# A change to a kernel

A Trainium2 kernel in raw Bass. Each change is traced through the code before it is run; then its result is given, and at the end why.

## The inputs

From the reference program:

~~~python
D_MODEL = 2048
BATCH = 1
SEQ = 256
DEPTH = 2
HEAD_DIM = 128
D_MIX = D_MODEL
N_HEADS_A = 10
N_HEADS_B = 6
N_HEADS_C = 8
N_HEADS_D = 8
IDX_HEADS = 16
IDX_DIM = 64
TOPK_MAX = 256
DILATED = ((128, 1), (512, 4), (2048, 16))
BLOCK = 128
ROPE_THETA = 10000.0
EPS = 1e-6
A_Q = N_HEADS_A * HEAD_DIM
IDX_Q = IDX_HEADS * IDX_DIM
B_W = N_HEADS_B * HEAD_DIM
C_W = N_HEADS_C * HEAD_DIM
D_W = N_HEADS_D * HEAD_DIM
SPLIT0 = (A_Q, HEAD_DIM, HEAD_DIM, IDX_Q, IDX_DIM, IDX_HEADS, B_W, B_W, B_W, D_MIX)
SPLIT1 = (C_W, C_W, C_W, D_W, D_W, D_W, N_HEADS_D, D_MIX)
IN0 = sum(SPLIT0)
IN1 = sum(SPLIT1)
F32 = jnp.float32
DEPTH_2 = 1
MIX_WIDTH = D_MODEL
NSA_HEADS = 8
NSA_KV_HEADS = 2
HEAD_DIM_2 = MIX_WIDTH // 2 // NSA_HEADS
NSA_WIDTH = NSA_HEADS * HEAD_DIM_2
GQA_GROUP = NSA_HEADS // NSA_KV_HEADS
KV_WIDTH = NSA_KV_HEADS * HEAD_DIM_2
ROPE_DIM = HEAD_DIM_2 // 4
ROPE_THETA_2 = 500000.0
CMP_LEN = 32
CMP_STRIDE = 16
CMP_HIDDEN = 2 * HEAD_DIM_2
SEL_LEN = 64
N_GATES = 3
def setup_inputs(seed=0):
    out = dict(first_inputs(seed))
    for name, value in second_inputs(seed + 1).items():
        if name != "x":
            out[name + "_2"] = value
    return out
def setup_inputs(seed=0):
    import zlib
    import numpy as np
    out = dict(_drawn_inputs(seed))
    spreads = {}
    factors = {'norm0': 3.512,
     'norm1': 4.839,
     'ff1_pre_g_2': 4.094,
     'ff1_post_g_2': 5.879,
     'mix_pre_g_2': 3.349,
     'mix_post_g_2': 13.265,
     'cmp_pos_k_2': 6.599,
     'nsa_gate_b_2': 46.309,
     'rg_b_a_2': 54.633,
     'rg_b_i_2': 40.988,
     'attn_out_g_2': 26.37,
     'rec_out_g_2': 26.669,
     'ff2_pre_g_2': 22.841,
     'ff2_post_g_2': 36.728,
     'ple_pre_g_2': 34.367,
     'ple_post_g_2': 25.248,
     'cmp_pos_v_2': 5.906,
     'conv_b_2': 4.946}
    for name, (base, spread) in spreads.items():
        noise = np.random.default_rng([zlib.crc32(name.encode()), seed]).standard_normal(out[name].shape)
        drawn = base * np.exp(spread * noise) if base else spread * noise
        out[name] = __import__('jax').numpy.asarray(drawn.astype(out[name].dtype))
    for name, factor in factors.items():
        out[name] = (out[name] * factor).astype(out[name].dtype)
    return out
~~~

## The kernel

This version passes the check below. Parts that the changes do not touch are left out, as marked.

~~~python
from contextlib import ExitStack
import numpy as np
import concourse.bass as bass
from concourse import mybir
F32 = mybir.dt.float32
F32R = mybir.dt.float32r
I32 = mybir.dt.int32
ACT = mybir.ActivationFunctionType
ALU = mybir.AluOpType
AX_X = mybir.AxisListType.X
P = 128
SEQ = 256
# ... lines 13 to 15 left out
BW = 512
UC = 4
UNIT = UC * BW
RAW = 4
PARTS = 2
DFF = 5632
FB = DFF // BW
HD = 128
# ... lines 24 to 45 left out
        both = np.stack([np.cos(ang), np.sin(ang)], 1).astype(np.float32)
# ... lines 47 to 65 left out
def build(nc, t):
    blocks, units_of, block_of = [], {}, {}
    def plan(w, c0, widths, chunks=KC):
        first = len(blocks)
# ... lines 70 to 72 left out
        return first
    def plan_other(units):
        return in_turn([(None, 0, 0, [None] * units)])
    def in_turn(several, turns=None):
        first = len(blocks)
        blocks.extend((None,) + b for b in several)
        if turns is None:
            turns = [n for n, b in enumerate(several) for _ in b[3]]
        for n in turns:
            b = first + n
            units_of.setdefault(b, []).append(len(block_of))
            block_of[len(block_of)] = (b, len(units_of[b]) - 1)
        for b in range(first, len(blocks)):
            blocks[b] = (units_of[b][0],) + blocks[b][1:]
        return first
    def out_blocks(w):
        k = [(c, UC) for c in range(0, KC, UC)]
        first = in_turn([(w, 0, BW, k), (w, BW, BW, k)], [0, 1] * 4)
        plan(w, 2 * BW, [BW] * 2)
        return first
# ... lines 93 to 123 left out
    PLE_GATE = plan(t["w_ple_gate_2"], 0, [BW] * 4)
    PROJ_LAST = plan(t["w_ple_proj_2"], 3 * BW, [BW], 2)
    KEPT = {PROJ_AT_FF: 0, PROJ_AT_FF + 1: 1, PROJ_AT_MIX: 2}
    N_UNITS = len(block_of)
# ... lines 128 to 135 stand in the diff
    pair_of, drains_before, drains = {}, {}, [0, 0]
    for b in range(len(blocks)):
        if b not in (FF1, FF2):
            beside_compressions = MIX_TOGETHER < b < MIX_Q and b not in CMP
# ... lines 140 to 142 left out
    turned_before, gained_before, n_turned, n_gained = {}, {}, 0, 0
    for name, steps, normed in (("n0", 8, True), ("y0", 8, False), ("n1", 8, True), ("y1", 8, False),
                                ("ff1", 8, True), ("h1", 2 * FB, False), ("mix", 8, True), ("attn", 4, True), ("p", 2, False),
                                ("ff2", 8, True), ("h2", 2 * FB, False), ("ple", 8, True)):
        turned_before[name], gained_before[name] = n_turned, n_gained
        n_turned += steps
        n_gained += steps if normed else 0
    with ExitStack() as ctx:
# ... lines 151 to 155 left out
        with nc.sbuf_tensor("w_lo", [P, RAW, UNIT], F32R) as w_lo:
            pass
        raw = sb("raw", [P, RAW, UNIT])
        w_hi = sb("w_hi", [P, RAW, UNIT], F32R)
# ... lines 160 to 172 left out
        with ExitStack() as parts_space:
# ... lines 174 to 177 left out
            xs_third = parts_space.enter_context(nc.sbuf_tensor("xs_third", [P, 1, 4, P], F32R))
            parts_space.enter_context(nc.sbuf_tensor("up_to_fourth", [P, 1024], F32))
            xs_fourth = parts_space.enter_context(nc.sbuf_tensor("xs_fourth", [P, 1, 4, P], F32R))
            parts_space.enter_context(nc.sbuf_tensor("up_to_first", [P, 3072], F32))
            xs_first = parts_space.enter_context(nc.sbuf_tensor("xs_first", [P, 2, 4, P], F32R))
        z = sb("z", [P, 2 * W1 + 48])
        with nc.sbuf_tensor("work", [P, 4096], F32) as work:
            pass
        with nc.sbuf_tensor("value_parts", [P, 32, 2, 32], F32R) as value_parts:
            pass
        with nc.sbuf_tensor("xs_lo", [P, 4, 4, P], F32R) as xs_lo:
            pass
        with nc.sbuf_tensor("xs", [P, 4, 4, P], F32) as xs:
# ... lines 191 to 193 left out
        with nc.sbuf_tensor("key_parts", [P, 32, 2, 32], F32R) as key_parts:
# ... lines 195 to 197 left out
        with nc.sbuf_tensor("forget_rest", [P, NT, SEQ], F32) as forget_rest:
# ... lines 199 to 206 left out
        ps = ctx.enter_context(nc.psum_tensor("ps", [P, 8, BW], F32))
# ... lines 208 to 228 left out
        GAIN = {"n0": 0, "n1": 16, "ff1": 32, "mix": 48, "attn": 64, "rec": 72, "ff2": 80, "ple": 96}
# ... lines 230 to 237 left out
        xs_runs = [(0, 2, xs_first), (2, 3, xs_third), (3, 4, xs_fourth)][0:max(1, NS - 1)]
# ... lines 239 to 241 left out
        x_pairs = lambda x, c, tt: x[:].rearrange("p (q c) n -> p q c n", c=UC)[:, SUMMED[0]:SUMMED[-1] + 1:SUMMED[1] - SUMMED[0], c, tt * P:(tt + 1) * P]
# ... lines 243 to 292 left out
        raw_landed = [sem(f"raw_landed_{j}") for j in range(RAW)]
# ... lines 294 to 296 left out
        parts_used = sem("parts_used")
        drained = [sem("even_drained"), sem("odd_drained")]
        st_scaled, st_turned, st_gained, st_hi, st_done = (
# ... lines 300 to 319 left out
        ff_tanh, ff_silu, hid_ready, added = (sem(n) for n in ("ff_tanh", "ff_silu", "hid_ready", "added"))
        xs_made, xs_hi_ready, xs_ready = sem("x_sums_made"), sem("x_sums_hi"), sem("x_sums_ready")
# ... lines 322 to 324 left out
        shared_done, p1_copied, rest_summed, rest_done, gates_summed, ups_summed = (
# ... lines 326 to 373 left out
            if b >= PLE_GATE:
                return ple_gate[:, :, c0:c0 + width]
            return res[:, :, c0:c0 + width]
# ... lines 377 to 383 stand in the diff
            pairs = count // 2
            if pairs >= 3:
                with eng.Fori(0, pairs) as i:
                    for r in range(2):
                        body(i * 2 + r, i, r)
            else:
                for n in range(2 * pairs):
                    body(n, n // 2, n % 2)
            for n in range(2 * pairs, count):
# ... lines 393 to 401 left out
        def landed_part(tile, u, j):
            b, place = block_of[u] if isinstance(u, int) else (FF1, 0)
            chunk = blocks[b][4][place]
            if chunk is None:
# ... lines 406 to 439 left out
        def keys_kept(n):
            return n >= 2 and jobs[n][0] is jobs[n - 2][0] and jobs[n][2] == jobs[n - 2][2]
# ... lines 442 to 469 left out
        def _(sp):
            def load(u, j, dst, src, first=False):
                if not first:
                    sp.wait_ge(parts_used, u - (RAW - 1))
                sp.dma_start(dst, src).then_inc(raw_landed[j], 16)
            def slot(j, chunks, width):
                return raw[:, j, :].rearrange("p (k n) -> p k n", k=UC)[:, 0:chunks, 0:width]
            def load_block(b):
                u, w, c0, width, units = blocks[b]
                for g, (k0, n) in enumerate(units):
# ... lines 480 to 491 left out
                    j = (u + g) % RAW
                    load(u + g, j, slot(j, n, width),
                         w[k0 * P:(k0 + n) * P, c0:c0 + width].rearrange("(k p) n -> p k n", p=P), u < RAW)
            def load_units(u0, u1):
                for u in range(u0, u1):
                    b, place = block_of[u]
                    _, w, c0, width, units = blocks[b]
                    j = u % RAW
                    if b in CMP:
                        w1 = t[("cmp_k_w1", "cmp_v_w1")[CMP.index(b)]]
# ... lines 502 to 507 left out
            def load_run(b, count):
                u, w, c0, width, units = blocks[b]
                def body(n, i, r):
                    for j, (k0, m) in enumerate(units):
# ... lines 512 to 514 left out
            def load_ff(b, gate, up, down, then):
                u0 = first_unit[b]
                def gate_up(u, i):
                    for m, w in enumerate((gate, up)):
# ... lines 519 to 521 left out
                def gate_and_up(u, i):
                    for j in range(4):
                        for m, w in enumerate((gate, up)):
                            slot_no = (2 * j + m) % RAW
# ... lines 526 to 531 left out
                gate_up(u0, 0)
                then()
                with sp.Fori(0, FB - 1) as i:
                    gate_and_up(i * 12 + (u0 + 8), i + 1)
                    down4(i * 12 + (u0 + 16), i)
                down4(u0 + 12 * FB - 4, FB - 1)
# ... lines 538 to 561 left out
            sp.wait_ge(parts_used, end_unit[CMP[0]])
# ... lines 563 to 614 left out
        def _(pe):
            at = [0]
            def unit(u, j, k0, n, width, bank, first, last, x=(x_hi, x_lo), half=None, low=None, mid=None):
                hi = w_hi[:, j, :].rearrange("p (k n) -> p k n", k=UC)
                lo = w_lo[:, j, :].rearrange("p (k n) -> p k n", k=UC)
                by_part = isinstance(u, int) and u < 2
                for c in range(n) if half is None else range(half * n // 2, (half + 1) * n // 2):
                    if mid and c == 1:
                        mid()
                    if by_part and c < n - 1:
                        pe.wait_ge(first_lo_ready, u * (UC - 1) + c + 1)
                    elif isinstance(u, int) and u in HALVED:
                        if c == 0:
                            pe.wait_ge(half_parts_ready, HALVED.index(u) + 1)
                        elif c == n // 2:
                            pe.wait_ge(parts_ready, u + 1)
                    elif by_part or c == 0:
                        pe.wait_ge(parts_ready, u + 1)
                    for tt in range(NT):
                        o = ps[:, bank + tt, 0:width]
                        s = slice(tt * P, (tt + 1) * P)
                        nc.tensor.matmul(o, x[0][:, k0 + c, s], hi[:, c, 0:width], start=first and c == 0, stop=False)
                        nc.tensor.matmul(o, x[0][:, k0 + c, s], lo[:, c, 0:width], start=False, stop=False)
                        if low is None:
                            m = nc.tensor.matmul(o, x[1][:, k0 + c, s], hi[:, c, 0:width], start=False,
                                                 stop=last and c == n - 1)
                if low is not None:
                    low()
                    for c in range(n):
                        for tt in range(NT):
                            m = nc.tensor.matmul(ps[:, bank + tt, 0:width], x[1][:, k0 + c, tt * P:(tt + 1) * P],
                                                 hi[:, c, 0:width], start=False, stop=last and c == n - 1)
                if half != 0:
                    m.then_inc(parts_used, 1)
            def unit_by_tile(u, j, k0, n, width, bank, first, last, x=(x_hi, x_lo), before=None, mid=None, low=None,
# ... lines 650 to 670 left out
                m.then_inc(parts_used, 1)
# ... lines 672 to 707 left out
            def turn(name, s, chunks, r=None, gain=False):
# ... lines 709 to 712 left out
                elif not isinstance(k, int) or k >= 2:
                    pe.wait_ge(st_done, k - 1)
# ... lines 715 to 721 left out
            def staged(name, g, next_unit):
                pe.wait_ge(st_hi, turned_before[name] + 2 * g + 2)
                next_unit(g, lambda: pe.wait_ge(st_done, turned_before[name] + 2 * g + 2))
# ... lines 725 to 733 left out
            def tiled_first_block(name, src, ready, next_unit, others=()):
# ... lines 735 to 747 left out
                for g in range(4):
                    def before(tt):
                        if tt and g < 3:
                            turn_tile(2 * g + 2)
                        pe.wait_ge(st_hi, turned_before[name] + 2 * g + tt + 1)
                    def low(tt):
                        pe.wait_ge(st_done, turned_before[name] + 2 * g + tt + 1)
# ... lines 755 to 835 left out
            def turn_y(layer, g):
                zz, c0 = ((z0, G0), (z1, G1))[layer]
                last = 16 * layer + 16
# ... lines 839 to 842 left out
                elif g == 1:
                    pe.wait_ge(qk_copied, last)
                    pe.wait_ge(negated, last)
                elif g == 2:
                    pe.wait_ge(probs_copied, last)
                    pe.wait_ge(out_written, last)
                else:
                    pe.wait_ge(st_done, turned_before[f"y{layer}"] + 4)
# ... lines 851 to 856 left out
            def next_y(layer):
                place = block_of[at[0]][1]
                s = turned_before[f"y{layer}"] + 2 * (place + 1)
                pe.wait_ge(st_hi if place else st_done, s)
                advance(1, low=lambda: pe.wait_ge(st_done, s))
# ... lines 862 to 908 left out
            def heads(n0, n1):
                for n in range(n0, n1):
# ... lines 911 to 928 left out
                    if n > n0:
# ... lines 930 to 956 left out
            first_block("n0", of_res, lambda s: pe.wait_ge(x_landed[s // 2] if s else x_first_tile_landed, 16),
# ... lines 958 to 976 left out
            for g in range(4):
                pe.wait_ge(idx_copied, g + 1)
                for tt, keys in enumerate((P, SEQ)):
# ... lines 980 to 1015 left out
            def first_gate_unit(b):
                def unit_of(g, low, before=None, mid=None):
# ... lines 1018 to 1020 left out
                    if before:
# ... lines 1022 to 1029 left out
                        unit_by_tile(u, u % RAW, g * UC, UC, BW, 2, g == 0, g == 3, before=before, mid=mid,
                                     low=low)
                    else:
                        unit(u, u % RAW, g * UC, UC, BW, 2, g == 0, g == 3, low=low)
                return unit_of
            def feed_forward(b, no, hname):
                u0 = first_unit[b]
                h0 = no * FB
                a0 = added_before(no)
                def product(u, bank):
                    for j in range(4):
                        unit(u + j, j, j * UC, UC, BW, bank, j == 0, j == 3)
# ... lines 1042 to 1047 left out
                                                    ident[:])
                        m.then_inc(st_turned, 1)
                def three(bank, held, moving, start=False, stop=False):
                    x, w = held, moving
# ... lines 1052 to 1058 stand in the diff
                    xsum = lambda m: [xs_hi[q][:, m], xs_lo[:, q, m]]
                    of = lambda w, c: [t[:, c] for t in w]
                    sums = lambda m: [t[:, m] for t in (ws_hi, ws_lo)]
                    def plain(bank, w):
                        for c in (2, 3):
                            for tt in range(NT):
# ... lines 1065 to 1071 stand in the diff
                        between()
# ... lines 1073 to 1078 stand in the diff
                    pe.wait_ge(ws_ready, n * 2 + 2)
                    three(3, x(1, 1), sums(2), False, p == 3).then_inc(ws_used, 1)
                    if before_rest:
                        before_rest()
                    pe.wait_ge(parts_ready, u + 1)
                    three(6, x(0, 0), of(gate, 0), first, last)
                    three(2, x(1, 0), of(gate, 1), False, p == 3).then_inc(parts_used, 1)
                    pe.wait_ge(parts_ready, u + 2)
                    m = three(7, xsum(2), of(up, 0), first, last)
                    if last:
                        m.then_inc(shared_done, 1)
                    m = three(0, xsum(3), of(up, 1))
                    if p == 3:
                        pe.wait_ge(plain_ready, n * 2 + 2)
                        m = plain(0, up)
                    m.then_inc(parts_used, 1)
# ... lines 1095 to 1102 stand in the diff
                        if last and j == 3:
                            last()
                        unit(u + j, j, 0, UC, BW, down_bank(i, j), True, True, (h_hi, h_lo))
                def turn_last():
# ... lines 1107 to 1112 left out
                def down_last(u):
                    pe.wait_ge(st_done, turned_before[hname] + 2 * FB)
                    for j in range(4):
                        pe.wait_ge(added, 4 * (FB - 1) + a0 + j - 1)
                        if j < 3:
                            unit(u + j, j, 0, UC, BW, 4 + 2 * (j % 2), True, True)
                        else:
                            unit_by_tile(u + j, j, 0, UC, BW, 4 + 2 * (j % 2), True, True, signal=True)
                def between_halves(i):
                    turn_hidden(i)
# ... lines 1123 to 1145 stand in the diff
            last_and_first_block("ff1", of_res, lambda s: pe.wait_ge(res_gained, s // 2 + 1), first_gate_unit(FF1))
            feed_forward(FF1, 0, "h1")
            def updated(no):
                return lambda s: pe.wait_ge(res_updated, 8 * no + s + 1)
            tiled_first_block("mix", of_res, updated(0), next_by_tile)
            def until(u):
                while at[0] < u:
# ... lines 1153 to 1156 left out
                    m = CMP.index(b)
                    j = at[0] % RAW
# ... lines 1159 to 1161 left out
                    if at[0] in HALVED:
                        pe.wait_ge(half_parts_ready, HALVED.index(at[0]) + 1)
# ... lines 1164 to 1173 left out
                    i.then_inc(parts_used, 1)
# ... lines 1175 to 1187 left out
            pe.wait_ge(st_done, turned_before["mix"] + 8)
            pe.wait_ge(rotated, 4)
            for m, c0 in enumerate((ZKC, ZVC)):
# ... lines 1191 to 1250 left out
            pe.wait_ge(st_done, turned_before["attn"] + 2)
            advance(1)
            pe.wait_ge(st_done, turned_before["attn"] + 4)
# ... lines 1254 to 1259 left out
            pe.wait_ge(st_done, turned_before["p"] + 2)
# ... lines 1261 to 1264 left out
            def product_of_tile(u, x, tt):
                b, place = block_of[u]
                _, _, _, width, units = blocks[b]
                j = u % RAW
# ... lines 1269 to 1272 left out
                for c in range(n):
                    first, last = place + c == 0, place == len(units) - 1 and c == n - 1
                    nc.tensor.matmul(o, x[0][:, k0 + c, s], hi[:, c, 0:width], start=first, stop=False)
                    nc.tensor.matmul(o, x[0][:, k0 + c, s], lo[:, c, 0:width], start=False, stop=False)
                    m = nc.tensor.matmul(o, x[1][:, k0 + c, s], hi[:, c, 0:width], start=False, stop=last)
# ... lines 1278 to 1284 left out
            product_of_tile(gate, (x_hi, x_lo), 1).then_inc(parts_used, 1)
            product_of_tile(proj, (p_hi, p_lo), 1).then_inc(parts_used, 1)
        @block.scalar
        def _(act):
# ... lines 1289 to 1316 left out
            def splits(u, j0, n):
                for k in range(n):
                    split_hi(u + k, (j0 + k) % RAW)
# ... lines 1320 to 1322 left out
            def drain(b):
# ... lines 1324 to 1331 left out
                act.wait_ge(parts_used, end_unit[b])
# ... lines 1333 to 1413 left out
            def run(b, count, zz, c0):
                u = first_unit[b]
                def body(n, i, r):
                    splits(n * 4 + (u + 2), 2, 4)
                    pair = pair_of[b + r]
                    act.wait_ge(parts_used, n * 4 + (u + 4))
# ... lines 1420 to 1449 left out
            def hi_group(name, g, gain=True):
                for s in (2 * g, 2 * g + 1):
                    dst = x_hi[:, g * UC:(g + 1) * UC, (s % 2) * P:(s % 2 + 1) * P]
                    if gain:
                        act.wait_ge(st_gained, gained_before[name] + s + 1)
                        nc.scalar.activation(dst, gained[:, s % 2], ACT.Copy).then_inc(st_hi, 1)
                    else:
                        act.wait_ge(st_turned, turned_before[name] + s + 1)
# ... lines 1458 to 1517 left out
            def copy_qk(n):
# ... lines 1519 to 1524 left out
                turned = slice(0, SEQ if keys_kept(n) else 2 * SEQ)
                nc.scalar.activation(qkT[:, n % 2, turned], ps[:, 7, turned], ACT.Copy).then_inc(qk_copied, 1)
# ... lines 1527 to 1575 left out
            def heads(n0, n1):
                held, rest, flush = lagging(advance)
                for n in range(n0, n1):
# ... lines 1579 to 1612 left out
            def mixer_heads():
# ... lines 1614 to 1616 left out
                for n in range(32, 48):
# ... lines 1618 to 1620 left out
                    if n == 36:
                        act.wait_ge(made["rec_ready"], 1)
                        act.wait_ge(parts_used, first_unit[MIX_Q2] + 2)
# ... lines 1624 to 1639 left out
            def y_hi(layer, g):
                for tt in range(NT):
                    s = 2 * g + tt
                    act.wait_ge(st_turned, turned_before[f"y{layer}"] + s + 1)
# ... lines 1644 to 1650 left out
            first_block("n0", norm=res_norm(x_there))
# ... lines 1652 to 1706 left out
            def feed_forward(b, no, hname):
                u0 = first_unit[b]
                h0 = no * FB
                def hidden_hi(i, dst=h_hi, bank=6):
                    for s in range(2):
                        act.wait_ge(st_turned, i * 2 + (turned_before[hname] + s + 1))
                        nc.scalar.activation(dst[:, 0:UC, s * P:(s + 1) * P],
                                             ps[:, bank + s, :].rearrange("p (k n) -> p k n", k=UC),
                                             ACT.Copy).then_inc(st_hi, 1)
                def gate_tanhs(u, i):
                    act.wait_ge(parts_used, u + 4)
                    if not isinstance(i, int) or i or h0:
# ... lines 1719 to 1722 left out
                def pair_hi(u, j, n):
                    for m in range(2):
                        act.wait_ge(raw_landed[j + m], u * 4 + (16 - 4 * j))
                        nc.scalar.activation(w_hi[:, j + m, UNIT // 2:], raw[:, j + m, UNIT // 2:],
                                             ACT.Copy).then_inc(plain_hi_ready, 1)
                    nc.scalar.activation(w_hi[:, j, 0:UNIT // 2], raw[:, j, 0:UNIT // 2], ACT.Copy).then_inc(hi_ready, 1)
                    act.wait_ge(ws_made, n * 4 + 2)
                    nc.scalar.activation(ws_hi[:, 0:2], ws[:, 0:2], ACT.Copy).then_inc(ws_hi_ready, 1)
                    act.wait_ge(ws_made, n * 4 + 4)
# ... lines 1732 to 1765 stand in the diff
                u = at[0] - 16
                splits(u + 10, 2, 3)
                hidden_hi(FB - 1, x_hi, 2)
                split_next(u + 13)
                split_next(at[0] - 2)
                for j in range(3):
                    if j < 2:
                        split_next(at[0] - 1 + j)
                    act.wait_ge(added, added_before(no) + 4 * (FB - 1) + j + 1)
                    tail_sums([out2[:, tt, j * BW:(j + 1) * BW] for tt in range(NT)], j, 2.0)
                for tt in range(NT):
                    act.wait_ge(tail_added, 2 * no + tt + 1)
# ... lines 1778 to 1780 left out
            def updated_norm(no):
                return res_norm(lambda g: act.wait_ge(res_updated, 8 * no + 2 * g + 2))
# ... lines 1783 to 1871 left out
            for s in range(2):
                act.wait_ge(st_turned, turned_before["p"] + s + 1)
# ... lines 1874 to 1880 left out
            act.wait_ge(parts_used, end_unit[MIX_OUT + 3])
# ... lines 1882 to 1890 left out
            for tt in range(NT):
                if tt == 0:
                    act.wait_ge(made["last_gate_tile"], 1)
                else:
                    nc.scalar.preload_act_table(ACT.Tanh)
                    act.wait_ge(parts_used, end_unit[b])
# ... lines 1897 to 1902 left out
        def _(dve):
# ... lines 1904 to 1912 left out
            def split_lo(u, j):
                if isinstance(u, int) and u in HALVED:
                    dve.wait_ge(half_hi_ready, HALVED.index(u) + 1)
# ... lines 1916 to 1932 left out
            def splits(u, j0, n):
                for k in range(n):
                    split_lo(u + k, (j0 + k) % RAW)
            def drain(b):
                kind = drain_kind[b]
                done = lambda: dve.wait_ge(parts_used, end_unit[b])
# ... lines 1939 to 1994 left out
            def reciprocal_root(dst=None):
                norms[0] += 1
                dve.wait_ge(root_ready, norms[0])
                if dst is not None:
                    V.reciprocal(dst, root).then_inc(rstd_ready, 1)
# ... lines 2000 to 2004 left out
            def lo_group(name, g, gain=True, between=None):
                banks = [ps[:, 6 + tt, :].rearrange("p (k n) -> p k n", k=UC) for tt in range(NT)]
                if gain:
                    for tt in range(NT):
                        dve.wait_ge(st_turned, turned_before[name] + 2 * g + tt + 1)
                        if g:
                            dve.wait_ge(st_done, turned_before[name] + 2 * g - 1 + tt)
# ... lines 2012 to 2016 left out
                for tt in range(NT):
                    dve.wait_ge(st_hi, turned_before[name] + 2 * g + tt + 1)
                    c = (slice(None), slice(g * UC, (g + 1) * UC), slice(tt * P, (tt + 1) * P))
                    V.tensor_tensor(x_lo[c], gained[:, tt] if gain else banks[tt], x_hi[c].bitcast(F32),
                                    ALU.subtract).then_inc(st_done, 1)
# ... lines 2022 to 2037 left out
            def gain_tile(name, g, tt):
                s = 2 * g + tt
                dve.wait_ge(st_turned, turned_before[name] + s + 1)
                if g:
                    dve.wait_ge(st_done, turned_before[name] + s - 1)
# ... lines 2043 to 2045 left out
            def lo_tile(name, g, tt):
                dve.wait_ge(st_hi, turned_before[name] + 2 * g + tt + 1)
                c = (slice(None), slice(g * UC, (g + 1) * UC), slice(tt * P, (tt + 1) * P))
                V.tensor_tensor(x_lo[c], gained[:, tt], x_hi[c].bitcast(F32), ALU.subtract).then_inc(st_done, 1)
            def tiled_first_block(name, update, norm, last, work_behind):
                first, second, third, fourth, fifth, sixth = work_behind
# ... lines 2052 to 2100 left out
            def rotate(zz, tt, c0, n, step, half, cos, sin, last=None):
# ... lines 2102 to 2112 left out
                else:
                    i.then_inc(last, 1)
# ... lines 2115 to 2152 left out
            def write_out(n):
# ... lines 2154 to 2164 left out
                for tt in range(NT):
                    if kind in ("selected", "window"):
                        dst = o_attn[:, tt, h * HD:(h + 1) * HD]
# ... lines 2168 to 2357 left out
            def y_lo(layer, g):
                for tt in range(NT):
                    s = 2 * g + tt
                    dve.wait_ge(st_hi, turned_before[f"y{layer}"] + s + 1)
                    c = (slice(None), slice(g * UC, (g + 1) * UC), slice(tt * P, (tt + 1) * P))
                    V.tensor_tensor(x_lo[c], ps[:, y_bank(layer, s), :].rearrange("p (k n) -> p k n", k=UC),
                                    x_hi[c].bitcast(F32), ALU.subtract).then_inc(st_done, 1)
            dve.wait_ge(cols_landed, 16)
            first_block("n0", norm=reciprocal_root)
# ... lines 2367 to 2484 left out
            def feed_forward(b, no, hname):
                u0 = first_unit[b]
                h0 = no * FB
                def hidden_lo(i, hi=h_hi, lo=h_lo, bank=6):
                    for s in range(2):
                        dve.wait_ge(st_hi, i * 2 + (turned_before[hname] + s + 1))
# ... lines 2491 to 2497 stand in the diff
                    xs_of = lambda m: xs[:, 0:NS, m]
                    step = [6 * no]
                    def done(ins):
                        step[0] += 1
                        ins.then_inc(xs_made, 1)
                        dve.wait_ge(xs_made, step[0])
                    V.tensor_tensor(xs_of(0), a[0, 1][0], a[1, 1][0], ALU.add)
                    V.tensor_tensor(xs_of(2), a[0, 0][0], a[0, 1][0], ALU.subtract)
                    done(V.tensor_tensor(low, a[0, 1][1], a[1, 1][1], ALU.add))
                    done(V.tensor_tensor(xs_of(0), xs_of(0), low, ALU.add))
                    V.tensor_tensor(xs_of(1), xs_of(0), a[0, 0][0], ALU.subtract)
                    done(V.tensor_tensor(low, a[0, 0][1], a[0, 1][1], ALU.subtract))
                    V.tensor_tensor(xs_of(2), xs_of(2), low, ALU.add)
                    done(V.tensor_tensor(xs_of(1), xs_of(1), a[0, 0][1], ALU.subtract))
                    done(V.tensor_tensor(xs_of(3), a[1, 0][0], xs_of(1), ALU.subtract))
                    done(V.tensor_tensor(xs_of(3), xs_of(3), a[1, 0][1], ALU.add))
                def x_sums_lo():
                    for k, (q0, q1, hi) in enumerate(xs_runs):
                        dve.wait_ge(xs_hi_ready, no * len(xs_runs) + k + 1)
                        V.tensor_tensor(xs_lo[:, q0:q1], xs[:, q0:q1], hi[:].bitcast(F32), ALU.subtract).then_inc(xs_ready, 1)
                def pair_plain_lo(j, n, halves=(0, 1)):
                    for m in halves:
                        dve.wait_ge(plain_hi_ready, n * 2 + (m + 1))
                        c = slice(UNIT // 2, UNIT)
                        V.tensor_tensor(w_lo[:, j + m, c], raw[:, j + m, c], w_hi[:, j + m, c].bitcast(F32),
                                        ALU.subtract).then_inc(plain_ready, 1)
                def pair_sums(j, n):
                    gate, up = (raw[:, j + m, 0:UNIT // 2].rearrange("p (k n) -> p k n", k=2) for m in (0, 1))
                    dve.wait_ge(plain_hi_ready, n * 2 + 2)
                    if not isinstance(n, int) or n:
                        dve.wait_ge(ws_used, n)
                    V.tensor_tensor(ws[:, 0], up[:, 0], gate[:, 0], ALU.subtract).then_inc(ws_made, 1)
                    dve.wait_ge(ws_made, n * 4 + 1)
                    V.tensor_tensor(ws[:, 1], up[:, 1], ws[:, 0], ALU.subtract).then_inc(ws_made, 1)
                    V.tensor_tensor(up[:, 0], up[:, 1], up[:, 0], ALU.subtract).then_inc(ws_made, 1)
                    dve.wait_ge(ws_made, n * 4 + 2)
                    V.tensor_tensor(ws[:, 2], gate[:, 1], ws[:, 1], ALU.subtract).then_inc(ws_made, 1)
                def pair_lo(u, j, n):
                    for m in range(2):
                        dve.wait_ge(hi_ready, u + (m + 1))
                        c = slice(0, UNIT // 2)
                        V.tensor_tensor(w_lo[:, j + m, c], raw[:, j + m, c], w_hi[:, j + m, c].bitcast(F32),
                                        ALU.subtract).then_inc(parts_ready, 1)
                def sums_lo(n):
                    dve.wait_ge(ws_made, n * 4 + 4)
                    for m, c in enumerate((slice(0, 2), slice(2, 3))):
                        dve.wait_ge(ws_hi_ready, n * 2 + (m + 1))
                        V.tensor_tensor(ws_lo[:, c], ws[:, c], ws_hi[:, c].bitcast(F32), ALU.subtract).then_inc(ws_ready, 1)
                def rests(i):
# ... lines 2547 to 2556 stand in the diff
                    c = i + (no * (FB - 1) + 1)
                    dve.wait_ge(parts_used, u + 8)
                    dve.wait_ge(rest_done, c)
# ... lines 2560 to 2565 left out
                    for tt in range(NT):
                        k = V.scalar_tensor_tensor(hid[:, tt], silu[:, tt], half_square[:, tt:tt + 1], up_rest[:, tt],
                                                   ALU.mult, ALU.mult)
                    k.then_inc(hid_ready, 1)
# ... lines 2570 to 2622 stand in the diff
                    pair_plain_lo(0, n)
                    down_added(u + 8, i, 2)
                    pair_sums(0, n)
                    sums_lo(n)
# ... lines 2627 to 2632 stand in the diff
                for j in range(4):
                    split_next(u + 10 + j)
                    down_added(u + 8, FB - 2, j)
                    if j == 2:
                        hidden_lo(FB - 1, x_hi, x_lo, 2)
                u = at[0] - 4
                dve.wait_ge(grow_landed, 32 * (no + 1))
                split_next(at[0] - 2)
                for j in range(3):
# ... lines 2642 to 2644 left out
                    dve.wait_ge(added, added_before(no) + 4 * (FB - 1) + j + 1)
                    if j < 2:
                        weighted(j)
                def last(tt):
                    if tt == 0:
                        dve.wait_ge(first_tile_done, 2 * no + 1)
                    else:
                        dve.wait_ge(parts_used, at[0])
# ... lines 2653 to 2659 left out
                def last_block(first):
                    def weigh(tt):
                        if tt:
                            dve.wait_ge(tail_added, 2 * no + 2)
                            link(weighted(3, (0 if first else 1,)))
                    return weigh
                return last, second_tile, (last_block(True), last_block(False))
            def nothing(tt=0):
                pass
            last, second_tile, last_block = feed_forward(FF1, 0, "h1")
# ... lines 2670 to 2673 left out
            tiled_first_block("mix", ff_update, reciprocal_root, last,
# ... lines 2675 to 2682 left out
            for m, pos in enumerate((POSK, POSV)):
# ... lines 2684 to 2705 left out
            for tap in range(4):
                for b in range(LB):
                    w = cols[:, CONV + 8 * tap + b:CONV + 8 * tap + b + 1]
                    src, dst = r_pad[:, b, tap:tap + SEQ], by_block(r1)[:, b, :]
                    if tap == 0:
                        i = V.tensor_scalar(dst, src, w, cols[:, CONVB + b:CONVB + b + 1], ALU.mult, ALU.add)
                    else:
                        i = V.scalar_tensor_tensor(dst, src, w, dst, ALU.mult, ALU.add)
# ... lines 2714 to 2772 left out
            def attention_gain(s):
                tt, g = s % 2, s // 2
                dve.wait_ge(st_turned, turned_before["attn"] + s + 1)
                if g:
                    dve.wait_ge(st_done, turned_before["attn"] + tt + 1)
# ... lines 2778 to 2787 left out
            for s in range(2):
                dve.wait_ge(st_hi, turned_before["p"] + s + 1)
                V.tensor_tensor(p_lo[:, :, s * P:(s + 1) * P],
                                ps[:, 6 + s, 0:2 * P].rearrange("p (k n) -> p k n", k=2),
                                p_hi[:, :, s * P:(s + 1) * P].bitcast(F32), ALU.subtract).then_inc(st_done, 1)
# ... lines 2793 to 2815 left out
            last, second_tile, last_block = feed_forward(FF2, 1, "h2")
# ... lines 2817 to 2825 left out
            def last_gated(tt):
                if tt == 0:
                    dve.wait_ge(first_tile_done, 4)
                else:
                    dve.wait_ge(parts_used, first_unit[b] + 1)
# ... lines 2831 to 2886 left out
~~~

## The check

Each version is built for the chip and then run in the instruction-level simulator with its race detector on. The run must end, and the outputs must be finite and agree with the reference within bounds. A version can fail by a data race, a semaphore race, a deadlock, NaN or inf, wrong values, a read of memory that it has not written, or a refusal by the build. The simulator fills memory that was never written with NaN and refuses most reads of bytes that still belong to an earlier tile.

## Change 1, to the kernel above

~~~diff
--- before.py
+++ after.py
@@ -128,8 +128,9 @@
     first_unit = [b[0] for b in blocks]
     TOGETHER = first_unit[MIX_TOGETHER]
     end_unit = [units_of[b][-1] + 1 for b in range(len(blocks))]
-    SUMMED = [0, 1, 2]
+    SUMMED, SUMMED_FIRST = [0, 1, 2, 3], [2, 3]
     NS = len(SUMMED)
+    NS_ALL = len(SUMMED_FIRST) + NS * (FB - 2)
     HALVED = sorted({first_unit[L1_REST] + 3, first_unit[L1_REST + 4] + 3, first_unit[L1_OUT + 1], first_unit[L1_OUT + 3],
                      first_unit[MIX_OUT + 3]} | set(range(TOGETHER, end_unit[CMP[0]] + 4))
                     | set(range(first_unit[MIX_Q2], first_unit[MIX_OUT])))
@@ -377,7 +378,11 @@
         def added_before(no):
             return no * 4 * FB + 2
         def down_bank(i, j):
-            return 4 + 2 * (j % 2 if isinstance(i, int) else (j + 1) % 2)
+            return 4 + 2 * (j % 2 if isinstance(i, int) and i >= FB - 2 else (j + 1) % 2)
+        def summed_of(i):
+            return SUMMED_FIRST if isinstance(i, int) and i == 0 else SUMMED
+        def sums_before(no, i):
+            return no * NS_ALL if isinstance(i, int) and i == 0 else i * NS + (len(SUMMED_FIRST) - NS + no * NS_ALL)
         def summed(b):
             return ps[:, 2 * pair_of[b]:2 * pair_of[b] + 2, 0:blocks[b][3]]
         def each(eng, count, body):
@@ -1052,7 +1057,7 @@
                     nc.tensor.matmul(ps[:, bank, :], x[0], w[0], start=start, stop=False)
                     nc.tensor.matmul(ps[:, bank, :], x[0], w[1], start=False, stop=False)
                     return nc.tensor.matmul(ps[:, bank, :], x[1], w[0], start=False, stop=stop)
-                def summed_pair(u, p, n, between=None, before_rest=None):
+                def summed_pair(u, p, n, pairs, between=None, before_rest=None):
                     j, k0, q = 2 * p % RAW, p * UC, SUMMED.index(p)
                     gate, up = ([w[:, j + m, :].rearrange("p (k n) -> p k n", k=UC) for w in (w_hi, w_lo)] for m in (0, 1))
                     x = lambda c, tt: [t[:, k0 + c, tt * P:(tt + 1) * P] for t in (x_hi, x_lo)]
@@ -1065,7 +1070,7 @@
                                 m = three(bank + tt, x(c, tt), of(w, c), p == 0 and c == 2,
                                           bank == 0 and p == 3 and c == 3)
                         return m
-                    first, last = q == 0, q == NS - 1
+                    first, last = p == pairs[0], p == pairs[-1]
                     pe.wait_ge(plain_ready, n * 2 + 1)
                     plain(2, gate)
                     if between:
@@ -1073,6 +1078,8 @@
                     if p < 3:
                         pe.wait_ge(plain_ready, n * 2 + 2)
                         plain(0, up)
+                    if first and pairs is SUMMED_FIRST:
+                        pe.wait_ge(xs_ready, (no + 1) * len(xs_runs))
                     pe.wait_ge(ws_ready, n * 2 + 1)
                     three(4, xsum(0), sums(0), first, last)
                     three(5, xsum(1), sums(1), first, last)
@@ -1095,8 +1102,8 @@
                 def down(u, i, last=None):
                     for j in range(4):
                         if j == 0:
-                            pe.wait_ge(rest_summed, i * 2 + (no * 2 * (FB - 1) + 2))
-                        if j == (0 if isinstance(i, int) else 1):
+                            pe.wait_ge(rest_summed, i * 2 + (2 * no * (FB - 1) + 2))
+                        if j == (0 if down_bank(i, 0) == 4 else 1):
                             pe.wait_ge(rest_done, i + (no * (FB - 1) + 1))
                         if j >= 2:
                             pe.wait_ge(added, i * 4 + (a0 + j - 1))
@@ -1123,23 +1130,25 @@
                     pe.wait_ge(added, i * 4 + a0)
                 def block_of_hidden(i, last=None):
                     u = i * 12 + (u0 + 8)
-                    n = i * NS + no * NS * (FB - 1)
+                    pairs = summed_of(i)
+                    n = sums_before(no, i)
                     pe.wait_ge(ff_silu, i + (h0 + 1))
                     for p in range(4):
-                        if p == 0:
-                            summed_pair(u, 0, n, lambda: between_halves(i),
-                                        lambda: pe.wait_ge(st_done, i * 2 + (turned_before[hname] + 2)))
-                        elif p in SUMMED:
-                            summed_pair(u + 2 * p, p, n + SUMMED.index(p))
+                        between = (lambda: between_halves(i)) if p == 0 else None
+                        turned = (lambda: pe.wait_ge(st_done, i * 2 + (turned_before[hname] + 2))) if p == pairs[0] else None
+                        if p in pairs:
+                            summed_pair(u + 2 * p, p, n + pairs.index(p), pairs, between, turned)
                         else:
-                            unit(u + 2 * p, 2 * p % RAW, p * UC, UC, BW, 2, False, p == 3)
-                            unit(u + 2 * p + 1, 2 * p % RAW + 1, p * UC, UC, BW, 0, False, p == 3)
+                            unit(u + 2 * p, 2 * p % RAW, p * UC, UC, BW, 2, p == 0, p == 3)
+                            if between:
+                                between()
+                            unit(u + 2 * p + 1, 2 * p % RAW + 1, p * UC, UC, BW, 0, p == 0, p == 3)
                     down(u + 8, i, last)
                 all_drained(pe, b)
                 product(u0 + 4, 0)
-                pe.wait_ge(xs_ready, (no + 1) * len(xs_runs))
-                with pe.Fori(0, FB - 2) as i:
-                    block_of_hidden(i)
+                block_of_hidden(0)
+                with pe.Fori(0, FB - 3) as i:
+                    block_of_hidden(i + 1)
                 block_of_hidden(FB - 2, turn_last)
                 down_last(u0 + 12 * FB - 4)
                 at[0] = u0 + 12 * FB
@@ -1732,34 +1741,49 @@
                     nc.scalar.activation(ws_hi[:, 2], ws[:, 2], ACT.Copy).then_inc(ws_hi_ready, 1)
                     nc.scalar.activation(w_hi[:, j + 1, 0:UNIT // 2], raw[:, j + 1, 0:UNIT // 2],
                                          ACT.Copy).then_inc(hi_ready, 1)
-                n0 = no * NS * (FB - 1)
                 gate_tanhs(u0, 0)
                 splits(u0 + 6, 2, 2)
-                act.wait_ge(xs_made, 6 * (no + 1))
-                for k, (q0, q1, dst) in enumerate(xs_runs):
-                    nc.scalar.activation(dst[:], xs[:, q0:q1], ACT.Copy).then_inc(xs_hi_ready, 1)
-                pair_hi(u0 + 8, 0, n0)
+                splits(u0 + 8, 0, 2)
+                def x_sums_hi():
+                    act.wait_ge(xs_made, 6 * (no + 1))
+                    for k, (q0, q1, dst) in enumerate(xs_runs):
+                        nc.scalar.activation(dst[:], xs[:, q0:q1], ACT.Copy).then_inc(xs_hi_ready, 1)
                 def block_of_hidden(i):
                     u = i * 12 + (u0 + 8)
+                    pairs = summed_of(i)
+                    if pairs is SUMMED_FIRST:
+                        splits(u + 2, 2, 1)
                     hidden_hi(i)
                     for p in range(1, 4):
-                        if p in SUMMED:
-                            pair_hi(u + 2 * p, 2 * p % RAW, i * NS + (n0 + SUMMED.index(p)))
+                        if pairs is SUMMED_FIRST and p == pairs[0]:
+                            x_sums_hi()
+                        if p in pairs:
+                            pair_hi(u + 2 * p, 2 * p % RAW, sums_before(no, i) + pairs.index(p))
+                        elif pairs is SUMMED_FIRST and p == 1:
+                            splits(u + 3, 3, 1)
                         else:
                             splits(u + 2 * p, 2 * p % RAW, 2)
-                    act.wait_ge(parts_used, u + (2 * SUMMED[-1] + 1))
+                    if pairs[-1] == 3:
+                        splits(u + 8, 0, 1)
+                    act.wait_ge(parts_used, u + (2 * pairs[-1] + 1))
                     nc.scalar.activation(gate_rest[:, 0], ps[:, 6, :], ACT.Copy).then_inc(p1_copied, 1)
-                    splits(u + 8, 0, 2)
+                    if pairs[-1] == 3:
+                        splits(u + 9, 1, 1)
+                    else:
+                        splits(u + 8, 0, 2)
                     act.wait_ge(gates_summed, i + (no * (FB - 1) + 1))
                     act.wait_ge(hid_ready, i + (h0 + 1))
                     for tt in range(NT):
                         k = nc.scalar.activation(silu[:, tt], gate_rest[:, tt], ACT.Tanh, scale=half_rstd[:, tt:tt + 1])
                     k.then_inc(ff_tanh, 1)
-                with act.Fori(0, FB - 2) as i:
+                def whole_block(i):
                     block_of_hidden(i)
                     u = i * 12 + (u0 + 8)
                     splits(u + 10, 2, 2)
-                    pair_hi(u + 12, 0, i * NS + (n0 + NS))
+                    pair_hi(u + 12, 0, sums_before(no, i + 1))
+                whole_block(0)
+                with act.Fori(0, FB - 3) as i:
+                    whole_block(i + 1)
                 block_of_hidden(FB - 2)
                 nc.scalar.preload_act_table(ACT.Sqrt)
                 at[0] = u0 + 12 * FB
@@ -2491,7 +2515,6 @@
                         V.tensor_tensor(lo[:, 0:UC, s * P:(s + 1) * P],
                                         ps[:, bank + s, :].rearrange("p (k n) -> p k n", k=UC),
                                         hi[:, 0:UC, s * P:(s + 1) * P].bitcast(F32), ALU.subtract).then_inc(st_done, 1)
-                n0 = no * NS * (FB - 1)
                 def x_sums():
                     a = {(c, tt): [x_pairs(x, c, tt).bitcast(F32) for x in (x_hi, x_lo)] for c in range(2) for tt in range(2)}
                     low = gate_rest[:, 0, 0:NS * P].rearrange("p (q n) -> p q n", q=NS)
@@ -2547,10 +2570,10 @@
                     c = i + (no * (FB - 1) + 1)
                     dve.wait_ge(p1_copied, c)
                     V.tensor_tensor(up_rest[:, 0], gate_rest[:, 0], ps[:, 5, :], ALU.add).then_inc(rest_summed, 1)
-                    dve.wait_ge(rest_summed, i * 2 + (no * 2 * (FB - 1) + 1))
+                    dve.wait_ge(rest_summed, i * 2 + (2 * no * (FB - 1) + 1))
                     dve.wait_ge(shared_done, c)
                     V.tensor_tensor(gate_rest[:, 1], up_rest[:, 0], ps[:, 7, :], ALU.add).then_inc(rest_summed, 1)
-                    dve.wait_ge(rest_summed, i * 2 + (no * 2 * (FB - 1) + 2))
+                    dve.wait_ge(rest_summed, i * 2 + (2 * no * (FB - 1) + 2))
                     V.tensor_tensor(up_rest[:, 1], gate_rest[:, 1], ps[:, 4, :], ALU.add)
                     V.tensor_tensor(up_rest[:, 0], up_rest[:, 0], ps[:, 4, :], ALU.add).then_inc(rest_done, 1)
                 def summed_product(u, i):
@@ -2570,53 +2593,63 @@
                 def first_product():
                     dve.wait_ge(ff_tanh, h0 + 1)
                     V.scalar_tensor_tensor(silu, silu, 1.0, ps[:, 2:4, :], ALU.add, ALU.mult).then_inc(ff_silu, 1)
-                    pair_plain_lo(0, n0)
-                    pair_sums(0, n0)
+                    splits(u0 + 8, 0, 2)
                     dve.wait_ge(ff_silu, h0 + 1)
                     dve.wait_ge(parts_used, u0 + 8)
                     for tt in range(NT):
                         k = V.scalar_tensor_tensor(hid[:, tt], silu[:, tt], half_square[:, tt:tt + 1], ps[:, tt, :],
                                                    ALU.mult, ALU.mult)
                     k.then_inc(hid_ready, 1)
-                    sums_lo(n0)
-                    pair_lo(u0 + 8, 0, n0)
                 def down_added(u, i, j):
                     dve.wait_ge(parts_used, u + (j + 1))
                     bank = down_bank(i, j)
                     o = out2[:, :, j * BW:(j + 1) * BW]
                     V.tensor_tensor(o, o, ps[:, bank:bank + 2, :], ALU.add).then_inc(added, 1)
                 splits(u0 + 6, 2, 2)
-                x_sums()
-                x_sums_lo()
                 first_product()
                 dve.wait_ge(added, added_before(no))
                 def block_of_hidden(i):
                     u = i * 12 + (u0 + 8)
+                    pairs = summed_of(i)
+                    if pairs is SUMMED_FIRST:
+                        splits(u + 2, 2, 1)
+                        hidden_lo(i)
                     for p in range(1, 4):
                         j = 2 * p % RAW
-                        if p in SUMMED:
-                            n = i * NS + (n0 + SUMMED.index(p))
+                        at_first = pairs is SUMMED_FIRST and p == pairs[0]
+                        if at_first:
+                            x_sums()
+                        if p in pairs:
+                            n = sums_before(no, i) + pairs.index(p)
                             pair_plain_lo(j, n, (0, 1) if p < 3 else (0,))
                             pair_sums(j, n)
+                            if at_first:
+                                x_sums_lo()
                             sums_lo(n)
                             pair_lo(u + 2 * p, j, n)
                             if p == 3:
                                 pair_plain_lo(j, n, (1,))
+                        elif pairs is SUMMED_FIRST and p == 1:
+                            splits(u + 3, 3, 1)
                         else:
                             splits(u + 2 * p, j, 2)
-                    rests(i)
-                    splits(u + 8, 0, 2)
+                    if pairs[-1] == 3:
+                        splits(u + 8, 0, 1)
+                        rests(i)
+                        splits(u + 9, 1, 1)
+                    else:
+                        rests(i)
+                        splits(u + 8, 0, 2)
                     summed_product(u, i)
                 def weighted(j, tiles=range(NT)):
                     for tt in tiles:
                         c = slice(j * BW, (j + 1) * BW)
                         i = V.tensor_tensor(ff_weighted[:, tt, c], out2[:, tt, c], grow[:, c], ALU.mult)
                     return i
-                hidden_lo(0)
-                with dve.Fori(0, FB - 2) as i:
+                def whole_block(i):
                     block_of_hidden(i)
                     u = i * 12 + (u0 + 8)
-                    n = i * NS + (n0 + NS)
+                    n = sums_before(no, i + 1)
                     for j in range(2):
                         splits(u + (10 + j), 2 + j, 1)
                         down_added(u + 8, i, j)
@@ -2627,6 +2660,9 @@
                     down_added(u + 8, i, 3)
                     pair_lo(u + 12, 0, n)
                     hidden_lo(i + 1)
+                whole_block(0)
+                with dve.Fori(0, FB - 3) as i:
+                    whole_block(i + 1)
                 block_of_hidden(FB - 2)
                 at[0] = u0 + 12 * FB
                 u = at[0] - 16
~~~

### Trace

**Step 1. Hunks in order.**
- `SUMMED` grows from [0,1,2] to [0,1,2,3], so NS=4. `SUMMED_FIRST`=[2,3] and `NS_ALL` are new.
- `down_bank` gains an `i >= FB - 2` test. `summed_of` and `sums_before` are new.
- PE `summed_pair`: takes `pairs`, derives `first`/`last` from it, and waits on `xs_ready` inside. Banks 4 to 7.
- PE `down`: the `rest_done` wait is keyed on the bank.
- PE `block_of_hidden`: block 0 is peeled; pairs 0 and 1 of it become plain `unit`s on banks 2/3 and 0/1.
- ACT: x sums move into block 0, `splits(u + 8, 0, 1)` moves before the `gate_rest` copy, block 0 is peeled.
- DVE: the same reshaping, with `hidden_lo(0)` inside block 0 and `x_sums` at pair 2.

**Step 2. Pair counters.** FB = 5632/512 = 11. `NS_ALL` = 2+4·9 = 38. `sums_before(0,0)`=0; block 1 gives 4+2−4=2; block 5 gives 18; block 9 gives 34, and its four pairs end at 38. For no=1, block 0 starts at 38 and block 1 at 40. PE, ACT and DVE all call the same function. `pairs.index(p)` gives 0,1 in block 0 and 0..3 later. The prefetch `pair_hi(u + 12, 0, sums_before(no, i + 1))` in `whole_block(0)` uses 2, which is block 1's pair 0. The peeled trips cover 0, then 1..8, then 9, so none is missed. `NS_ALL` agrees with the traffic.

**Step 3. Are four-pair shapes legal?** `xs_runs[0:max(1,NS-1)]` now has three runs: (0,2), (2,3), (3,4). `x_pairs` slices 0:4:1. `low` is `gate_rest[:, 0, 0:512]`, exactly BW if its row is a bank wide, as the copy from `ps[:, 6, :]` shows. `xs` is [P,4,4,P], so index 3 exists. `xs_fourth` is newly used: ACT writes it in the `xs_runs` loop before the PE reads it, behind `xs_ready` at 3·(no+1). Its address lies in `parts_space`, with `z` allocated afterwards over the same region. Lines 160 to 177 are left out, so whether some other live buffer covers it cannot be read here. Its placement between explicit fillers gives no sign of a clash.

**Step 4. Can the moved x sums deadlock?** Block 0, pair 2. DVE: `x_sums()` (six `xs_made`), then `pair_plain_lo` waiting `plain_hi_ready`. ACT: `x_sums_hi()` waits `xs_made` 6, increments `xs_hi_ready` three times, then `pair_hi` increments `plain_hi_ready`. DVE then runs `pair_sums`, which releases ACT's `ws_made` waits, then `x_sums_lo`, then `sums_lo`. PE waits `plain_ready`, then `xs_ready`, then `ws_ready`, in the order in which DVE supplies them. No cycle.

**Step 5. Does `low` collide with ACT's write of `gate_rest[:, 0]`?** That ACT copy waits `parts_used` u+7, which the PE reaches only in pair 3, after `xs_ready`, after DVE has used `low`. For no=1 the earlier Tanh reads precede `ff_tanh`, on which DVE waits in `first_product`. Ordered.

**Step 6. `xs_lo` and `xs` share an address** by the `with ... pass` form. Each run is subtracted in place only after its own `xs_hi_ready`, and ACT has read that run by then. The three runs cover all four rows once.

**Step 7. Block 0 unit order, u=u0+8.** ACT's `hi_ready` order: u and u+1 (`splits(u0 + 8, 0, 2)`), u+2, u+3, then the pairs u+4..u+7, u+8, u+9. DVE's `parts_ready` order is the same. PE: unit(u) on bank 2 needs u+1, supplied in `first_product`. `between_halves` transposes hidden; ACT `hidden_hi` follows `splits(u+2)`, whose load needs only `parts_used` u0+7, from the first up product. DVE `hidden_lo` follows its own u+2, then u+3. PE's unit(u+1) and unit(u+2) need nothing later. No hang appears.

**Step 8. PSUM in block 0.** Bank 2/3 is rewritten after `ff_silu`, incremented by the DVE instruction that read `ps[:, 2:4, :]`. Bank 0/1 is rewritten after `between()`, whose transposes consume `hid`; the exact wait is in a left-out line, but the same between-then-bank-0 order is retained. Start flags: units start at `p == 0`; pair 2's plain products use start False, as `p == 0` fails. Banks 4 to 7 start with `first` at p=2, and bank 6 waits `turned`, since p == pairs[0]. Each bank is therefore begun once; pair 3 stops them all.

**Step 9. Pair 3 as a summed pair, new in later blocks.** PE runs plain gate after `plain_ready` 2n+1, skips plain up, and runs it last after 2n+2. DVE does half 0, sums, `pair_lo`, then half 1: supply matches. The `parts_used` increments remain two: gate after `three(2, ...)`, up after `plain(0, up)`. `ws` is rewritten only after `ws_used` n, and `ws_hi` follows `ws_made`, so the earlier pair's reads are done.

**Step 10. Early `splits(u + 8, 0, 1)`.** The load of u+8 needs `parts_used` u+5, which is pair 2's gate. ACT has already issued pair 3's conversion by then, and pair 2's PE work needs nothing after it. DVE meets `hi_ready` u+9 before `rests`, whose `p1_copied` comes later from ACT. `splits(u+9)` follows on both engines. w_lo slot 0 is free because the landed load already implied unit u+4 finished.

**Step 11. Down banks.** Blocks 0 to 8 now give 6,4,6,4; block 9 gives 4,6,4,6. PE and DVE share `down_bank`. In block 0, j=0 uses 6/7 after `rest_summed` 2, by which bank 6 was copied and bank 7 added; j=1 uses 4/5 and waits `rest_done`. Right for both forms.

**Step 12. Second feed-forward.** `xs_made` 6·(no+1), `xs_hi_ready` 3·no+k+1, `rest_summed` 20·no: ten blocks times two. `pair_sums` with int n=38 waits `ws_used` 38, which the first pass delivered. The removed `n0` has no remaining printed use in these functions.

**Step 13. Weighing.** No printed line gives a race, hang or miscount. The riskiest new access is `xs_fourth` and the late x sums: the PE's read closes at `pe.wait_ge(xs_ready, (no + 1) * len(xs_runs))`, while its memory overlay rests on unseen lines. The forecast is a pass.

Verdict before the run: it passes the check (chance of passing: 80 in 100).

### Result

The version passed the check. It also gave the right result on a Trainium2 chip.

## Why change 1 passed

A near version failed with a data race:

~~~text
PsumBankConflict: PSUM bank conflict (core 0): DVE READ(ps) and the earlier PE WRITE(ps) both use PSUM bank 6, partitions 0-31, and nothing orders them: the earlier instruction is PE instruction #7419 and engine DVE is only synchronized with PE instructions through #7416.
Prior Instruction I-7120 :  PE Matmult out=[dt.float32@ps_set+3072:[[4096, 128], [1, 512]]] in=[dt.float32r@w_hi_set+2048:[[8192, 128], [1, 512]], dt.float32r@x_lo_set:[[4096, 128], [1, 128]]] start_tensor_calc=False stop_tensor_calc=False tile_size=(128, 128) tile_position=(0, 0) 
[cut]
~~~

From that version to this one:

~~~diff
--- before.py
+++ after.py
@@ -379,5 +379,5 @@
             return no * 4 * FB + 2
         def down_bank(i, j):
-            return 4 + 2 * (j % 2 if isinstance(i, int) and i == FB - 2 else (j + 1) % 2)
+            return 4 + 2 * (j % 2 if isinstance(i, int) and i >= FB - 2 else (j + 1) % 2)
         def summed_of(i):
             return SUMMED_FIRST if isinstance(i, int) and i == 0 else SUMMED
~~~

The change holds because `down_bank` still gives the banks that `down_last` writes. For hidden block FB - 1 = 10 the PE does not call `down_bank`; it hard-codes `4 + 2 * (j % 2)`, that is 4, 6, 4, 6. The reader's bank comes from `bank = down_bank(i, j)` in `down_added`. With `i >= FB - 2`, blocks 9 and 10 both give 4, 6, 4, 6, while the peeled integer block 0 gives 6, 4, 6, 4, like the loop trips.

The near version had `i == FB - 2`. For i = 10 it therefore gave 6, 4, 6, 4: the j = 0 read went to bank 6. The message fits. `ps_set+3072` is bank 6, `w_hi_set+2048` is slot 1, and the other operand is `x_lo`: the third matmul of `unit(u + 1, 1, ...)` in `down_last`. DVE is ordered only through #7416, likely the last matmul of j = 0, three before #7419. Bank 6 was also the wrong bank for j = 0.

The DVE instruction is cut and its call for block 10 is in left-out lines. But the two versions differ only in what `down_bank` gives for integer blocks above 9, and the PE calls it for no such block, so the repair itself points to that read.

The deciding rule is the message's: nothing may leave two engines unordered on one bank in the same 32-partition quadrant. The PSUM page of the Trainium skill likewise gives such a collision as a hardware error. The near version on a chip: not run.

The trace in hindsight. The forecast was right, but step 11, which should have decided it, skipped block 10. Its words "PE and DVE share `down_bank`" are false there: `down_last` writes banks 4, 6, 4, 6 from a literal, and only `down_bank(10, j)` could drift from it. The table for blocks 0 to 9 recounts correctly, as do 0, 2, 18, 34 and 38 in step 2 and the 20·no of step 12. Step 3 on the `xs_fourth` overlay and step 8 on the wait inside `between()` rested on left-out lines; the pass shows no clash or race there in the simulator, and the separate chip run gave the right result. Step 13 named late x sums as riskiest, not the bank rule for the final block.

To carry over. When an integer test on a block index is changed because another block is peeled, evaluate the bank function for every integer block, the epilogue included, and compare it with any place where the other engine hard-codes its bank.
